# A change to a kernel

A Trainium2 kernel in Tile. Each change is traced through the code before it is run; then its result is given, and at the end why.

## The reference

~~~python
import numpy as np
def setup_inputs():
    return {
        "x": np.random.randn(8192, 8192).astype(np.float32),
        "k": 1,
    }
def reference(x: np.ndarray, k: int) -> np.ndarray:
    return np.rot90(x, k)
import numpy as _np_drawn
_drawn = setup_inputs
def setup_inputs():
    _np_drawn.random.seed(146725708)
    return _drawn()
~~~

## The kernel

This version passes the check below.

~~~python
import copy
import concourse.bass as bass
import concourse.tile as tile
from concourse import mybir
P = 128
R = 1024
T = R // P
W = 4096
G = 4
J = W // (G * P)
CH = G * P
F = G * R
SLOTS = T * J - 1
END = T // 2
H = 2
LAND = 2
OUTS = 3
LINE = 1024
HEAD = 224
def whole_reads(nc):
    for fn in nc.m.functions:
        for block in fn.blocks:
            for n, ins in enumerate(block.instructions):
                if not isinstance(ins, mybir.InstDMACopy):
                    continue
                src = ins.ins[0]
                ap = [list(d) for d in src.ap]
                if len(ap) == 3 and ap[2][0] == 1 and ap[1][0] == ap[2][1]:
                    ap = [ap[0], [1, 1], [1, ap[1][1] * ap[2][1]]]
                    block.instructions[n] = copy.replace(
                        ins,
                        ins=[copy.replace(src, ap=ap)],
                        ant_dge_precooked=False,
                    )
def slot(kk, t, j):
    at = t * J + j if kk % 2 == 0 else J + t + j * T
    return (at + kk // 2 * (J + 1)) % SLOTS
def kernel_body(tc: tile.TileContext, x: bass.AP, k: bass.AP, out: bass.AP):
    nc = tc.nc
    assert k == 1, f"only k=1 supported, got {k}"
    nc.at_finalize(whole_reads)
    N, M = x.shape
    dt = x.dtype
    macros = [(r0, c0) for r0 in range(0, N, R) for c0 in range(0, M, W)]
    KK = len(macros)
    n_out = KK * J
    n_load = KK * T
    assert T == J
    outs = [(kk, range(T), [j]) for kk in range(KK - 1) for j in range(J)]
    wide = T // END
    for t in range(0, T, END):
        for j in range(0, J, wide):
            outs.append((KK - 1, range(t, t + END), range(j, j + wide)))
    assert len(outs) == n_out
    order = [(kk, a, b) for kk in range(KK) for a in range(T) for b in range(J)]
    for i, (kk, t, j) in enumerate(order):
        if i >= SLOTS:
            pk, pj, pt = order[i - SLOTS]
            assert slot(kk, t, j) == slot(pk, pt, pj)
    with tc.tile_critical():
        head = nc.alloc_sbuf_tensor("head", [P, HEAD], dt)
        ident, scratch = head[:, :P], head[:, P : P + 1]
        bufs = [nc.alloc_sbuf_tensor(f"buf{i}", [P, F], dt) for i in range(LAND + OUTS)]
        ring = nc.alloc_sbuf_tensor("ring", [P, SLOTS * CH], dt)
        for b in bufs:
            assert nc.lookup_mloc(b).addr % LINE == 0
        ps = [
            nc.alloc_psum_tensor(f"ps{h}", [P, F // H], mybir.dt.float32)
            for h in range(H)
        ]
        s_id = nc.alloc_semaphore("s_id")
        s_land = [nc.alloc_semaphore(f"s_land{i}") for i in range(LAND + OUTS)]
        s_store = [nc.alloc_semaphore(f"s_store{i}") for i in range(LAND + OUTS)]
        s_rev = nc.alloc_semaphore("s_rev")
        s_first = nc.alloc_semaphore("s_first")
        s_half = nc.alloc_semaphore("s_half")
        s_ev = nc.alloc_semaphore("s_ev")
        def load_buf(m):
            if m < T:
                return m % (LAND + OUTS)
            return LAND + 2 if m == T else (m - T - 1) % LAND
        def out_buf(n):
            e = n - (n_out - J)
            if e < 0:
                return LAND + (n + 1) % OUTS
            ends = [load_buf(n_load - 2)]
            ends += [LAND + (n_out - J + i + 1) % OUTS for i in range(OUTS)]
            ends += [load_buf(n_load - 1)]
            return ends[e % len(ends)]
        pieces, rev = {}, {}
        done = 0
        for m in range(n_load):
            kk, t = divmod(m, T)
            got = []
            if m >= T:
                full = (s_half, H * (m - T + 1))
                first = (s_first, m - T + 2)
            else:
                full = None
                first = (s_first, 1) if t == T - 1 else None
            begin = wide if kk == KK - 1 else 1
            cuts = [0, begin, J - 1, J] if t == T - 1 else [0, J - 1, J]
            if m < T - 1:
                cuts = [0, J]
            for lo, hi in zip(cuts[:-1], cuts[1:]):
                got.append((lo, hi, first if hi == J else full if lo == 0 else None))
                done += 1
                for j in range(lo, hi):
                    rev[m, j] = done
            pieces[m] = got
        def runs(kk, t, lo, hi):
            at = [slot(kk, t, j) for j in range(lo, hi)]
            i = 0
            while i < len(at):
                n = 1
                step = at[i + 1] - at[i] if i + 1 < len(at) else 1
                if step > 0:
                    while i + n < len(at) and at[i + n] - at[i + n - 1] == step:
                        n += 1
                else:
                    step = 1
                yield lo + i, n, at[i], step
                i += n
        def load(e, m):
            r0, c0 = macros[m // T]
            b = load_buf(m)
            e.dma_start(
                out=bufs[b][:], in_=x[r0 + m % T * P : r0 + (m % T + 1) * P, c0 : c0 + W]
            ).then_inc(s_land[b], 16)
        def uses_before(n_or_m, buf):
            return sum(buf(i) == buf(n_or_m) for i in range(n_or_m))
        for m in range(LAND + OUTS):
            load(nc.sync, m)
        with nc.Block() as block:
            @block.gpsimd
            def _(e):
                e.memset(ident, 0.0).then_inc(s_id, 1)
                e.wait_ge(s_id, 1)
                e.affine_select(
                    out=ident,
                    in_=ident,
                    compare_op=mybir.AluOpType.not_equal,
                    fill=1.0,
                    base=0,
                    pattern=[[-1, P]],
                    channel_multiplier=1,
                ).then_inc(s_id, 1)
            @block.sync
            def _(e):
                for m in range(LAND + OUTS, n_load):
                    last = [i for i in range(m) if load_buf(i) == load_buf(m)]
                    e.wait_ge(s_rev, rev[last[-1], J - 1])
                    load(e, m)
                for b in range(LAND + OUTS):
                    n = sum(out_buf(i) == b for i in range(n_out))
                    if n:
                        e.wait_ge(s_store[b], 16 * n)
            @block.vector
            def _(e):
                for m in range(n_load):
                    kk, t = divmod(m, T)
                    b = load_buf(m)
                    a = bufs[b][:].rearrange("p (j c) -> p j c", c=CH)
                    e.wait_ge(s_land[b], 16 * (uses_before(m, load_buf) + 1))
                    for lo, hi, wait in pieces[m]:
                        if wait:
                            e.wait_ge(*wait)
                        for j, n, at, step in runs(kk, t, lo, hi):
                            v = ring[:, at * CH : (at + (n - 1) * step + 1) * CH]
                            i = e.tensor_copy(
                                out=bass.AP(
                                    tensor=v.tensor,
                                    offset=v.offset,
                                    ap=[v.ap[0], [step * CH, n], [1, CH]],
                                ),
                                in_=a[:, j : j + n, ::-1],
                            )
                        i.then_inc(s_rev, 1)
            @block.tensor
            def _(e):
                seen = {}
                def wait(sem, n):
                    if seen.get(sem, 0) < n:
                        seen[sem] = n
                        e.wait_ge(sem, n)
                e.wait_ge(s_id, 2)
                for n, (kk, ts, js) in enumerate(outs):
                    blocks = [(j, g) for j in reversed(js) for g in range(G)]
                    half = len(blocks) // H
                    rows = len(ts) * P
                    def transpose(t, b):
                        j, g = blocks[b]
                        if n:
                            wait(s_ev, H * (n - 1) + b // half + 1)
                        wait(s_rev, rev[kk * T + t, j])
                        at = slot(kk, t, j) * CH + g * P
                        f = b % half * rows + (t - ts[0]) * P
                        i = e.transpose(
                            ps[b // half][:, f : f + P], ring[:, at : at + P], ident
                        )
                        if t == ts[-1] and b % half == half - 1:
                            i.then_inc(s_half, 1)
                        elif t == ts[0] and b == len(blocks) - 1:
                            i.then_inc(s_first, 1)
                    order = [(t, b) for b in range(len(blocks)) for t in ts]
                    if js[0] == 0:
                        order.sort()
                    for t, b in order:
                        transpose(t, b)
            @block.scalar
            def _(e):
                e.wait_ge(s_id, 2)
                e.copy(scratch, ident[:, :1])
                for n, (kk, ts, js) in enumerate(outs):
                    r0, c0 = macros[kk]
                    rows = len(ts) * P
                    b = out_buf(n)
                    for h in range(H):
                        if h == 0:
                            stores = uses_before(n, out_buf)
                            loads = [i for i in range(n_load) if load_buf(i) == b]
                            if stores:
                                e.wait_ge(s_store[b], 16 * stores)
                            elif loads:
                                e.wait_ge(s_rev, rev[loads[-1], J - 1])
                        e.wait_ge(s_half, H * n + h + 1)
                        e.copy(
                            bufs[b][:, h * F // H : (h + 1) * F // H], ps[h][:]
                        ).then_inc(s_ev, 1)
                    top = M - c0 - (js[-1] + 1) * CH
                    e.wait_ge(s_ev, H * (n + 1))
                    e.dma_start(
                        out=out[
                            top : top + len(js) * CH, r0 + ts[0] * P : r0 + ts[0] * P + rows
                        ].rearrange("(g m) f -> m g f", m=P),
                        in_=bufs[b][:].rearrange("m (g f) -> m g f", f=rows),
                    ).then_inc(s_store[b], 16)
_INS = ['x', 'k']
_OUTS = [((8192, 8192), 'float32')]
_NUMBERS = {'k': 1}
def kernel(**inputs):
    import numpy as _np
    import concourse.bacc as _bacc
    import concourse.tile as _tile
    from concourse import mybir as _mybir
    from concourse.bass_utils import run_bass_kernel_spmd as _run
    nc = _bacc.Bacc("TRN2", target_bir_lowering=False, num_devices=1)
    arrays, args = {}, []
    for name in _INS:
        if name in _NUMBERS:
            args.append(_NUMBERS[name])
            continue
        a = _np.ascontiguousarray(inputs[name])
        if a.dtype.kind in "iu":
            a = a.astype(_np.int64)
        arrays[f"in_{name}_dram"] = a
        args.append(nc.dram_tensor(f"in_{name}_dram", a.shape, _mybir.dt.from_np(a.dtype), kind="ExternalInput").ap())
    for i, (shape, dtype) in enumerate(_OUTS):
        dt = _mybir.dt.from_np(_np.dtype(dtype))
        args.append(nc.dram_tensor(f"out_{i}_dram", shape, dt, kind="ExternalOutput").ap())
    with _tile.TileContext(nc) as tc:
        kernel_body(tc, *args)
    r = _run(nc, [arrays], core_ids=[0])
    got = tuple(r.results[0][f"out_{i}_dram"] for i in range(len(_OUTS)))
    return got[0]
~~~

## The check

Each version is built for the chip and then run in the instruction-level simulator with its race detector on. The run must end, and the outputs must be finite and agree with the reference within bounds. A version can fail by a data race, a semaphore race, a deadlock, NaN or inf, wrong values, a read of memory that it has not written, or a refusal by the build. The simulator fills memory that was never written with NaN and refuses most reads of bytes that still belong to an earlier tile. Tile gives a tile its slot at its first write; tiles of one tag take their slots in the order in which the code first writes them, while other ready work may be reordered; a deadlock over slots is found when the kernel is built. The race detector takes semaphore waits and drains, with what follows from them, as order. Queue order serves between TensorE's matmuls and transposes, except in the row-tile case below; on another engine it does not order a compute instruction's write after an earlier compute instruction's read, whatever the distance. It also counts as data races, when nothing orders them, two engines on one PSUM bank and 32-partition quadrant, reads included; two matmuls from different row tiles of one tiling mode into one bank and quadrant; and two Pool instructions in which different Q7 cores both read or both write the same 16 partitions, the cores being counted from each operand's start partition. A wait on an engine's compute instruction covers its earlier compute instructions. Most reads of SBUF or PSUM bytes last written under another tensor's name are refused, padding included.

## Change 1, to the kernel above

~~~diff
--- before.py
+++ after.py
@@ -15,6 +15,8 @@
 H = 2
 LAND = 2
 OUTS = 3
+FEW = 16
+LEFT = 4
 LINE = 1024
 HEAD = 224
 def whole_reads(nc):
@@ -52,6 +54,19 @@
         for j in range(0, J, wide):
             outs.append((KK - 1, range(t, t + END), range(j, j + wide)))
     assert len(outs) == n_out
+    n_few = n_out - J + 2
+    kk, ts, js = outs[n_few]
+    assert len(js) == 2 and END * P * H * G == F
+    blocks = [(j, g * P, P) for j in reversed(js) for g in range(G)]
+    few = [[(js[-1], g * P // 2 + h * FEW, P // 2) for g in range(G)] for h in range(H)]
+    outs[n_few] = (kk, ts, js, few)
+    outs.insert(n_few + 1, (kk, ts, js, [blocks[2 : 2 + G], blocks[2 + G :]]))
+    n_out += 1
+    def halves(n):
+        if len(outs[n]) == 4:
+            return outs[n][3]
+        blocks = [(j, g * P, P) for j in reversed(outs[n][2]) for g in range(G)]
+        return [blocks[: len(blocks) // H], blocks[len(blocks) // H :]]
     order = [(kk, a, b) for kk in range(KK) for a in range(T) for b in range(J)]
     for i, (kk, t, j) in enumerate(order):
         if i >= SLOTS:
@@ -75,16 +90,17 @@
         s_first = nc.alloc_semaphore("s_first")
         s_half = nc.alloc_semaphore("s_half")
         s_ev = nc.alloc_semaphore("s_ev")
+        s_few = nc.alloc_semaphore("s_few")
         def load_buf(m):
             if m < T:
                 return m % (LAND + OUTS)
             return LAND + 2 if m == T else (m - T - 1) % LAND
         def out_buf(n):
-            e = n - (n_out - J)
+            e = n - (KK * J - J)
             if e < 0:
                 return LAND + (n + 1) % OUTS
             ends = [load_buf(n_load - 2)]
-            ends += [LAND + (n_out - J + i + 1) % OUTS for i in range(OUTS)]
+            ends += [LAND + (KK * J - J + i + 1) % OUTS for i in range(OUTS)]
             ends += [load_buf(n_load - 1)]
             return ends[e % len(ends)]
         pieces, rev = {}, {}
@@ -151,8 +167,29 @@
                     last = [i for i in range(m) if load_buf(i) == load_buf(m)]
                     e.wait_ge(s_rev, rev[last[-1], J - 1])
                     load(e, m)
+                kk, ts, js, _ = outs[n_few]
+                b = out_buf(n_few)
+                top = M - macros[kk][1] - (js[-1] + 1) * CH
+                left = macros[kk][0] + ts[0] * P
+                rows = len(ts) * P
+                for h in range(H):
+                    e.wait_ge(s_ev, H * n_few + h + 1)
+                    for at in (0, 2 * FEW):
+                        for d in range(LEFT):
+                            first = top + h * FEW + at + d
+                            e.dma_start(
+                                out=bass.AP(
+                                    tensor=out.tensor,
+                                    offset=out[first : first + 1, left : left + 1].offset,
+                                    ap=[[LEFT * M, FEW // LEFT], [4 * FEW * M, G], [1, rows]],
+                                ),
+                                in_=bufs[b][
+                                    at + d : at + FEW : LEFT, h * F // H : (h + 1) * F // H
+                                ].rearrange("m (g f) -> m g f", f=rows),
+                            ).then_inc(s_few, 16)
+                e.wait_ge(s_few, 16 * 2 * H * LEFT)
                 for b in range(LAND + OUTS):
-                    n = sum(out_buf(i) == b for i in range(n_out))
+                    n = sum(out_buf(i) == b and i != n_few for i in range(n_out))
                     if n:
                         e.wait_ge(s_store[b], 16 * n)
             @block.vector
@@ -184,56 +221,66 @@
                         seen[sem] = n
                         e.wait_ge(sem, n)
                 e.wait_ge(s_id, 2)
-                for n, (kk, ts, js) in enumerate(outs):
-                    blocks = [(j, g) for j in reversed(js) for g in range(G)]
-                    half = len(blocks) // H
+                for n, (kk, ts, js, *_) in enumerate(outs):
+                    parts = halves(n)
                     rows = len(ts) * P
-                    def transpose(t, b):
-                        j, g = blocks[b]
+                    def transpose(t, h, b):
+                        j, off, width = parts[h][b]
                         if n:
-                            wait(s_ev, H * (n - 1) + b // half + 1)
+                            wait(s_ev, H * (n - 1) + h + 1)
                         wait(s_rev, rev[kk * T + t, j])
-                        at = slot(kk, t, j) * CH + g * P
-                        f = b % half * rows + (t - ts[0]) * P
+                        at = slot(kk, t, j) * CH + off
+                        f = b * rows + (t - ts[0]) * P
                         i = e.transpose(
-                            ps[b // half][:, f : f + P], ring[:, at : at + P], ident
+                            ps[h][:width, f : f + P], ring[:, at : at + width], ident
                         )
-                        if t == ts[-1] and b % half == half - 1:
+                        if t == ts[-1] and b == len(parts[h]) - 1:
                             i.then_inc(s_half, 1)
-                        elif t == ts[0] and b == len(blocks) - 1:
+                        elif t == ts[0] and h == H - 1 and b == len(parts[h]) - 1:
                             i.then_inc(s_first, 1)
-                    order = [(t, b) for b in range(len(blocks)) for t in ts]
+                    order = [
+                        (t, h, b) for h in range(H) for b in range(len(parts[h])) for t in ts
+                    ]
                     if js[0] == 0:
                         order.sort()
-                    for t, b in order:
-                        transpose(t, b)
+                    for t, h, b in order:
+                        transpose(t, h, b)
             @block.scalar
             def _(e):
                 e.wait_ge(s_id, 2)
                 e.copy(scratch, ident[:, :1])
-                for n, (kk, ts, js) in enumerate(outs):
+                for n, (kk, ts, js, *_) in enumerate(outs):
                     r0, c0 = macros[kk]
+                    parts = halves(n)
                     rows = len(ts) * P
                     b = out_buf(n)
                     for h in range(H):
                         if h == 0:
-                            stores = uses_before(n, out_buf)
+                            stores = [i for i in range(n) if out_buf(i) == b]
                             loads = [i for i in range(n_load) if load_buf(i) == b]
-                            if stores:
-                                e.wait_ge(s_store[b], 16 * stores)
+                            if stores and stores[-1] == n_few:
+                                e.wait_ge(s_few, 16 * 2 * H * LEFT)
+                            elif stores:
+                                e.wait_ge(s_store[b], 16 * sum(i != n_few for i in stores))
                             elif loads:
                                 e.wait_ge(s_rev, rev[loads[-1], J - 1])
                         e.wait_ge(s_half, H * n + h + 1)
+                        width = parts[h][0][2]
+                        f = len(parts[h]) * rows
                         e.copy(
-                            bufs[b][:, h * F // H : (h + 1) * F // H], ps[h][:]
+                            bufs[b][:width, h * F // H : h * F // H + f], ps[h][:width, :f]
                         ).then_inc(s_ev, 1)
-                    top = M - c0 - (js[-1] + 1) * CH
+                    if n == n_few:
+                        continue
+                    groups = sum(len(part) for part in parts)
+                    top = M - c0 - js[0] * CH - groups * P
+                    left = r0 + ts[0] * P
                     e.wait_ge(s_ev, H * (n + 1))
                     e.dma_start(
-                        out=out[
-                            top : top + len(js) * CH, r0 + ts[0] * P : r0 + ts[0] * P + rows
-                        ].rearrange("(g m) f -> m g f", m=P),
-                        in_=bufs[b][:].rearrange("m (g f) -> m g f", f=rows),
+                        out=out[top : top + groups * P, left : left + rows].rearrange(
+                            "(g m) f -> m g f", m=P
+                        ),
+                        in_=bufs[b][:, : groups * rows].rearrange("m (g f) -> m g f", f=rows),
                     ).then_inc(s_store[b], 16)
 _INS = ['x', 'k']
 _OUTS = [((8192, 8192), 'float32')]
~~~

### Trace

1. Hunks in the diff's order.
 - Constants: FEW=16, LEFT=4.
 - `outs`: entry `n_few` becomes a 4-tuple with `few`, another entry is inserted after it, `n_out` grows by 1, and `halves(n)` is new.
 - Setup: semaphore `s_few`; `out_buf` now uses `KK * J`.
 - Sync: sixteen small stores from `bufs[b]` to `out`, a wait on `s_few`, and a changed final `s_store` count.
 - TensorE: blocks carry an offset and a width, and write `ps[h][:width, ...]`.
 - ScalarE: waits, copy shapes and the store row `top` change; the store of `n_few` is skipped.

2. Indices. KK=16, J=T=8, so the first 120 entries are ordinary and the last 8 cover kk=15 with END=4, wide=2. `n_few = 128 - 8 + 2` = 122, whose entry is (15, range(0,4), range(4,6)). The assert gives 4*128*2*4 = 4096 = F. `blocks` holds (5, 0/128/256/384) and then (4, 0/128/256/384). After the insert there are 129 entries: 122 is few, 123 carries `blocks[2:6]` and `blocks[6:]`, 124 is the old 123, and 125..128 are t=4..7. Both changed entries have four members, so `halves` and the four-name unpack in sync work.

3. Does few plus the rest cover all 1024 rows? Few part h takes j=5 at offsets g*64 + h*16, width 64, so partition p of group g holds reversed column 64g+16h+p. The DMAs send p = at+d+4i for at in {0,32}, d in 0..3, i in 0..3. The destination row is `top + h*FEW + at + d` + 4i + 64g, the same number. With h=0 the offsets within 64 are 0..15 and 32..47; with h=1 they are 16..31 and 48..63. Rows 0..255 are thus written once each. Element order also matches: source dims are (4 partitions, 4 groups, 512), destination counts are (4, 4, 512). The largest ring offset is 208+64=272, below 512. Closed.

4. Entry 123: six groups, `top = M - c0 - 4*512 - 768`, which is M-c0-2816. Block (5,256) belongs at M-c0-3072+256, equal. Part 0 fills 4*512=2048 columns and part 1 fills 1024, copied to buffer columns 2048..3071; the store reads `:3072`. No unwritten column is read. For an ordinary entry groups is 4 with rows 1024, or 8 with rows 512, so `groups*rows` is 4096 and `top` equals the old value.

5. `whole_reads` meets the new sources: [[4 rows,4],[512,4],[1,512]] passes `ap[1][0] == ap[2][1]` and becomes one run of 2048 per partition. The count is unchanged at 8192 elements, and the row half is contiguous. For entry 123 it becomes 3072. Is a partition step of four rows legal? The Trainium skill's single-row requirement on dim 0 concerns compute engines; for DMA it warns about later dims stepping partitions. Here only dim 0 steps partitions, and the later run stays inside the row. Each engine gets few descriptors, far below 65,535.

6. Transposes of width 64: input [128,64], output [64,128], identity [128,128]; the contraction is still 128 partitions, so there is one row tile. Each few block takes 512 fp32 columns, one bank, and there is no accumulation. ACT then reads `ps[h][:64, :2048]`, all of it written, and writes 64 partitions of the buffer; the DMAs read partitions 0..47 at most. Nothing unwritten is read.

7. PSUM order. Entry n half h waits `s_ev >= 2(n-1)+h+1`. For n=122, h=0 this is 243, the copy of entry 121 half 0. For 123 it is 245 and 246. ACT reads after `s_half >= 2n+h+1`. Each entry still raises `s_half` exactly twice, at the last t of the last block of each half: b=3 in both halves of 122, b=3 then b=1 in 123. Does the unequal part length disturb order? The h,b,t order finishes half 0 first; only js[0]==0 entries are sorted, and there t=last ends h=0 before h=1. Counts match at each entry, so no TensorE/ScalarE bank overlap arises.

8. `s_first`: once per entry, at t=ts[0], h=1, last b. The greatest DVE wait is m=127: `first = (s_first, 121)`, met by entry 120, unchanged. `full` there is 240, entries 0..119. The last wrapped slot, i=1023, replaces order index 960, i.e. (15,0,0), which entry 120 reads at t=0 under the sort. Entries 122 and 123 read j=4 and 5 at t=0..3, which nothing later overwrites. `rev` waits use the same j. Closed.

9. Buffers. `ends` = [1,3,4,2,0]. So 120→1, 121→3, 122→4, 123→2, 124→0, 125→1, 126→3, 127→4, 128→2. Entry 122 first waits `s_store[4]` at 16*40 (entries 1,4..118). Entry 127 finds `stores[-1] == n_few` and waits `s_few >= 256`; sixteen DMAs of 16 give exactly 256, so only all of them together meet it. Could an older store in buffer 4 still be live? Entry 122 already waited for those on the same queue. Entry 128 waits 41 stores of buffer 2, including 123. Entries 124 and 120 wait the final `rev` of loads 127 and 126, whose conditions need only entries up to 120 and 119.

10. New reads of buffer 4: sync waits `s_ev >= 245` before the h=0 DMAs and 246 before h=1. Those values are the ACT copies of entry 122, halves 0 and 1, and increments come only from ACT copies in order. ACT's skipped wait on its own `s_ev` guarded only its own store, which is also skipped. The sixteen writes touch disjoint rows, and entry 123's rows start at +256, so no DRAM bytes are shared. The `s_ev` waits come after all loads on sync, so no load is held up by them.

11. Cycle check: sync waits for entry 122, which needs loads 120..123 and earlier evacuations; ACT at 127 waits for sync's DMAs, which need only 245 and 246. No edge leads back. The final waits are `s_few` 256, then per-buffer counts excluding 122: buffer 4 has 40+1=41, buffer 2 has 42, buffer 3 has 42, buffer 1 has two, buffer 0 has one. Each equals the number issued by ACT, since `n_out` is 129.

12. Weighing: no fault was found. The riskiest access is the stride-four read of buffer 4 by sync beside its reuse at entry 127; `e.wait_ge(s_few, 16 * 2 * H * LEFT)` on ScalarE closes the reuse, and `e.wait_ge(s_ev, H * n_few + h + 1)` closes the read. Remaining doubt lies with the builder's handling of the partition-strided slice. The forecast is a pass.

Verdict before the run: it passes the check (chance of passing: 88 in 100).

### Result

The version passed the check. It also gave the right result on a Trainium2 chip.

## Why change 1 passed

A near version deadlocked:

~~~text
DeadlockException: Deadlock detected!
simulate(): machine quiescent with 40 timeline(s) still parked — deadlock:
  core 0 I-341: parked on SemWait { wait: SyncWait { sync_type: semaphore, id: 108, ant_name: Some("s_store2"), wait_mode: sem_ge_imm, wait_value: Some(672), wait_reg: None }, receive_overhead_ns: 0 }
  core 0 I-5532: parked on SemWait { wait: SyncWait { sync_type: semaphore, id: 114, ant_name: Some("s_ev"), wait_mode: sem_ge_imm, wait_value: Some(255), wait_reg: None }, receive_overhead_ns: 29 }
~~~

From that version to this one:

~~~diff
--- before.py
+++ after.py
@@ -257,8 +257,10 @@
                     for h in range(H):
                         if h == 0:
-                            stores = uses_before(n, out_buf)
+                            stores = [i for i in range(n) if out_buf(i) == b]
                             loads = [i for i in range(n_load) if load_buf(i) == b]
-                            if stores:
-                                e.wait_ge(s_store[b], 16 * stores)
+                            if stores and stores[-1] == n_few:
+                                e.wait_ge(s_few, 16 * 2 * H * LEFT)
+                            elif stores:
+                                e.wait_ge(s_store[b], 16 * sum(i != n_few for i in stores))
                             elif loads:
                                 e.wait_ge(s_rev, rev[loads[-1], J - 1])
~~~

The easiest place to break was ScalarE's guard before reusing a buffer, because entry 122 (`n_few`) no longer issues a store: `if n == n_few: continue`. Sync stores it instead, sixteen DMAs that raise `s_few`.

Buffer 4 holds 40 entries (1, 4, ..., 118), then 122, then 127. In the near version `uses_before` counts 41 at entry 127 and waits `s_store4` at 656, while only 40 stores, 640, have been issued. ScalarE parks before entry 127's first copy.

The message agrees. `s_ev` 255 is that copy, and TensorE's wait for it is 2*(128-1)+0+1 at entry 128, so I-5532 is likely TensorE. `s_store2` 672 is 42 stores (40, then 123 and 128); the last never comes, so I-341 is likely sync. The `s_store4` wait itself is not among the printed lines.

The passing version tests `stores[-1] == n_few` and waits `s_few` at 256. Sixteen DMAs of 16 make exactly 256, so the wait also proves that every read of buffer 4 has ended. The Trainium skill's DMA page states the rule: only the full increment means the data has landed. `sum(i != n_few for i in stores)` would leave entry 122 out of a later count; here no entry after 127 uses buffer 4, so it changes none.

The trace in hindsight. The forecast was right. Step 9 decided it: entry 127 waits `s_few >= 256`, and entry 122 is left out of the `s_store` counts. Step 11's final counts recount correctly: buffers 0 to 4 take 1, 2, 42, 42 and 41 stores, 128 in all, which is 129 entries less entry 122. 

Step 12's open doubt, the builder's handling of the partition-strided slice, is settled by the build, the simulator pass and the separate right result on the chip. Step 5 had left the stride-four source without a stated DMA rule; the chip result covers this use.

To carry over. When one entry's store moves to another engine and semaphore, recount each wait on the old semaphore without that entry, and make the buffer's next writer wait for the new semaphore's full total.
